# A change to a kernel

A Trainium2 kernel in Tile. Each change is traced through the code before it is run; then its result is given, and at the end why.

## The inputs

From the reference program:

~~~python
D_MODEL = 1024
BATCH = 1
SEQ = 1024
DEPTH = 2
CTX_LEN = 256
GRID_W = 64
N_MIXERS = 3
EPS = 1e-6
D_FF = 4 * D_MODEL
ATTN_HEADS = 8
ATTN_HD = D_MODEL // ATTN_HEADS // 2
ATTN_VD = 2 * ATTN_HD
QK_COLS = ATTN_HEADS * 2 * ATTN_HD
V_COLS = ATTN_HEADS * ATTN_VD
Q_BLOCK = 128
ROPE_BASE = 10000.0
S5_GROUP = 16
S5_GROUPS = D_MODEL // S5_GROUP
S5_STATE = 64
S5_CHUNK = 128
LRU_BW = 256
LRU_WIDTH = ((4 * D_MODEL // 3 + LRU_BW - 1) // LRU_BW) * LRU_BW
LRU_BLOCKS = LRU_WIDTH // LRU_BW
LRU_C = 8.0
CONV_W = 4
CONV_LEFT = 2
kernel_name = "hybrid_diffattn_s5_rglru_ctxprefix"
~~~

The reference program's inputs, by name, type and shape:

~~~text
x: float32 [1, 1024, 1024]
c: float32 [1, 1024]
ctx: float32 [1, 256, 1024]
c_ctx: float32 [1024]
ada_w: float32 [2, 1024, 6144]
ada_b: float32 [2, 6144]
norm_g: float32 [2, 4, 1024]
mlp_w1: float32 [2, 1024, 4096]
mlp_w2: float32 [2, 4096, 1024]
attn_w_qkv: float32 [1, 1024, 3072]
attn_w_o: float32 [1, 1024, 1024]
attn_lambda: float32 [1, 4, 64]
attn_subln: float32 [1, 128]
s5_a_re: float32 [1, 2, 64, 64]
s5_a_im: float32 [1, 2, 64, 64]
s5_b_re: float32 [1, 2, 64, 64, 16]
s5_b_im: float32 [1, 2, 64, 64, 16]
s5_c_re: float32 [1, 2, 64, 16, 64]
s5_c_im: float32 [1, 2, 64, 16, 64]
s5_log_dt: float32 [1, 2, 64]
s5_d: float32 [1, 1024]
s5_w_glu: float32 [1, 1024, 2048]
lru_w_in: float32 [0, 1024, 3072]
lru_conv_w: float32 [0, 4, 1536]
lru_conv_b: float32 [0, 1536]
lru_w_gate: float32 [0, 2, 2, 6, 256, 256]
lru_b_gate: float32 [0, 2, 2, 1536]
lru_a_param: float32 [0, 2, 1536]
lru_w_out: float32 [0, 1536, 1024]
~~~

## The kernel

This version passes the check below. Parts that the changes do not touch are left out, as marked.

~~~python
import numpy as np
import concourse.bass as bass
import concourse.tile as tile
from concourse import mybir
F32 = mybir.dt.float32
F32R = mybir.dt.float32r
I32 = mybir.dt.int32
AF = mybir.ActivationFunctionType
ALU = mybir.AluOpType
AX = mybir.AxisListType
KB = 256
EPS = 1e-6
# ... lines 13 to 46 left out
class Ring:
    def __init__(self, items):
        self.items, self.i = list(items), -1
    def next(self):
        self.i += 1
        return self.items[self.i % len(self.items)]
class Prog:
    def __init__(self, tc, I, out, dbg=None, stop=None):
        self.tc, self.nc, self.I, self.out = tc, tc.nc, I, out
        self.dbg = dbg or (lambda name, ap: None)
        self.stop = stop
        self.bg, self.epi, self.epi_at = [], [], 0
    def dma(self, out, in_):
        return self.nc.sync.dma_start(out=out, in_=in_)
    @staticmethod
    def view(t, off, dims):
        o = int(off * KB)
        return shaped(t[:, o : o + int(np.prod(dims))], dims)
# ... lines 65 to 68 left out
    def hv(self, off, *dims):
        return self.view(self.H, off, dims)
    def wv(self, off, *dims):
        return self.view(self.W, off, dims)
    def bank(self, i, n=512):
        return self.PS[:, i * 512 : i * 512 + n]
    def step(self, n=1):
        while n and self.bg:
            try:
                next(self.bg[0])
                n -= 1
            except StopIteration:
                self.bg.pop(0)
    def drain(self):
        while self.bg:
            self.step()
    def stages(self, fns, gap=None):
        at = max([self.epi_at] + [at + len(f) for at, f in self.epi]) if gap is None else self.epi_at
        self.epi.append((at, list(fns)))
        self.epi_at = at + (gap or 1)
    def advance(self, n=1000):
        while n and self.epi:
            i = min(range(len(self.epi)), key=lambda j: self.epi[j][0])
            at, fns = self.epi[i]
            fns.pop(0)()
            self.epi[i] = (at + 1, fns)
            if not fns:
                self.epi.pop(i)
            n -= 1
    def mm3(self, out, ah, al, bh, bl, first, last, **kw):
# ... lines 99 to 101 left out
        mm(out, al, bh, start=False, stop=last, **kw)
    def split(self, hi, lo, src, lo_eng=None):
        self.nc.scalar.activation(hi, src, AF.Copy)
        (lo_eng or self.nc.vector).tensor_tensor(lo, src, hi.bitcast(F32), ALU.subtract)
# ... lines 106 to 115 left out
    def setup(self):
        nc, I = self.nc, self.I
        c = self.cst
        self.ident = c.tile([128, 128], F32, name="ident")
        self.dma(self.ident, I["ident"])
# ... lines 121 to 126 left out
        rows, rows2, rows3 = self.fv(0, 128), self.fv(0.5, 128)[0:96], self.fv(1, 128)[0:64]
# ... lines 128 to 136 left out
        self.dma(rows[0:8, :], I["c"].rearrange("o (k p) -> (o k) p", p=128))
        self.dma(rows[8:16, :], I["c_ctx"].rearrange("(k p) -> k p", p=128))
        b = self.misc.next()
        nc.tensor.transpose(b[:, 0:16], rows[0:16, :], self.ident[0:16, 0:16])
# ... lines 141 to 144 left out
        self.raw = Ring([self.wv(4 * i, 1024) for i in range(4)] + [self.f0(24.5 + 4 * i, 1024) for i in range(4)])
        self.xs = Ring([self.f0(8.5 + 8 * i, 2, 1024) for i in range(4)] + [self.fv(0, 2, 1024)])
        self.x0 = self.x_load(0, nc.scalar)
        self.quarter0 = [self.ada_quarter_load(0, seg, 0) for seg in (1, 0)]
        self.dma(rows2, I["ada_b"].rearrange("l (s p) -> (l s) p", p=128))
# ... lines 150 to 154 left out
        self.dma(rows3, I["norm_g"].rearrange("l s (k p) -> (l s k) p", p=128))
# ... lines 156 to 158 left out
    def ada(self, l, seg, acc):
        return self.ada_steps(l, seg, acc, self.raw)
    def ada_load(self, w, l, seg, k):
        self.dma(w, self.I["ada_w"][l, 128 * k : 128 * k + 128, 1024 * seg : 1024 * seg + 1024])
    def ada_product(self, w, k, acc):
        for j in range(4):
            self.nc.tensor.matmul(
                acc[32 * j : 32 * j + 32, 0:256], self.scT[:, 2 * k : 2 * k + 32], w[:, 256 * j : 256 * j + 256],
                start=k == 0, stop=k == 7)
    def ada_steps(self, l, seg, acc, raw):
        for k in range(8):
            w = raw.next()
            self.ada_load(w, l, seg, k)
            self.ada_product(w, k, acc)
# ... lines 173 to 188 stand in the diff
    def ada_cols(self, l, seg, acc):
        nc, t = self.nc, self.adat
        for h in range(2):
            nc.tensor.transpose(acc[:, 128 * h : 128 * h + 128], t[:, 128 * h : 128 * h + 128], self.ident)
        m = self.modc[:, l, seg]
        mv = m.rearrange("p m (j h) -> p m j h", h=2)
        nc.vector.tensor_tensor(mv, acc[:, 0:256].rearrange("p (h j r) -> p r j h", h=2, j=4)[:, 0:2], mv, ALU.add)
        if seg in (1, 4):
            nc.vector.tensor_scalar(m, m, 1.0, None, ALU.add)
        if seg in (1, 2, 4, 5):
            g = self.ng[:, l, {1: 0, 2: 1, 4: 2, 5: 3}[seg]]
            nc.vector.tensor_tensor(m, m, bcast(g, 1, 2), ALU.mult)
    def ada_quarter_load(self, l, seg, q):
        ws = [shaped(self.raw.next(), (4, 256)) for _ in range(2)]
        c0 = 1024 * seg + 256 * q
        for i, w in enumerate(ws):
            self.dma(w, self.I["ada_w"][l].rearrange("(k p) n -> p k n", p=128)[:, 4 * i : 4 * i + 4, c0 : c0 + 256])
        return ws
    def ada_quarter(self, ws, l, seg, q, acc):
        nc = self.nc
        for k in range(8):
            for j in range(2):
                nc.tensor.matmul(acc[32 * j : 32 * j + 32, 0:128], self.scT[:, 2 * k : 2 * k + 32],
                                 ws[k // 4][:, k % 4, 128 * j : 128 * j + 128], start=k == 0, stop=k == 7)
        t = self.adat[0:64, 128 * seg : 128 * seg + 128]
        nc.vector.tensor_copy(t, acc[0:64, 0:128])
        nc.tensor.transpose(acc[:, 0:64], t, self.ident[0:64, 0:64])
        m = self.modc[:, l, seg, :, 2 * q : 2 * q + 2]
        nc.vector.tensor_tensor(m, acc[:, 0:64].rearrange("p (j r) -> p r j", j=2)[:, 0:2], m, ALU.add)
        if seg == 1:
            nc.vector.tensor_scalar(m, m, 1.0, None, ALU.add)
            nc.vector.tensor_tensor(m, m, bcast(self.ng[:, l, 0, 2 * q : 2 * q + 2], 1, 2), ALU.mult)
    def ada_half_load(self, ws, l, seg, half):
        c0 = 1024 * seg + 512 * half
        for kk, w in enumerate(ws):
            self.dma(w, self.I["ada_w"][l].rearrange("(k p) n -> p k n", p=128)[:, 2 * kk : 2 * kk + 2, c0 : c0 + 512])
    def ada_half_products(self, ws, l, seg, half, acc):
        nc = self.nc
        for k in range(8):
            for j in range(4):
                nc.tensor.matmul(acc[32 * j : 32 * j + 32], self.scT[:, 2 * k : 2 * k + 32],
                                 ws[k // 2][:, k % 2, 128 * j : 128 * j + 128], start=k == 0, stop=k == 7)
# ... lines 231 to 233 left out
        m = self.modc[:, l, seg, :, 4 * half : 4 * half + 4]
        nc.vector.tensor_tensor(m, acc.rearrange("p (j r) -> p r j", j=4)[:, 0:2], m, ALU.add)
        if seg in (1, 4):
            nc.vector.tensor_scalar(m, m, 1.0, None, ALU.add)
        if seg in (1, 2, 4, 5):
            g = self.ng[:, l, {1: 0, 2: 1, 4: 2, 5: 3}[seg], 4 * half : 4 * half + 4]
            nc.vector.tensor_tensor(m, m, bcast(g, 1, 2), ALU.mult)
    def rows_out(self, l, acc):
        nc = self.nc
        nc.tensor.transpose(acc[0:96, 0:128], self.modc[:, l].rearrange("p s m k -> p (s m k)"), self.ident)
        t = self.adat[0:96, 0:128]
        nc.vector.tensor_copy(t, acc[0:96, 0:128])
        self.dma(self.rowd[l].rearrange("s m (k p) -> (s m k) p", p=128), t)
        yield
    def row_bc(self, dst, l, seg, m):
        self.dma(dst, self.rowd[l, seg, m].partition_broadcast(128))
    def tile_dma(self, dram, i, slot, store=False):
# ... lines 251 to 254 left out
        for sh in range(4):
            s = slot[32 * sh : 32 * sh + 32]
# ... lines 257 to 260 left out
    def pair_dma(self, dram, pair, slot, eng=None):
# ... lines 262 to 264 left out
        for sh in range(4):
            (eng or self.nc.sync).dma_start(out=slot[32 * sh : 32 * sh + 32].rearrange("p a b -> p (a b)"), in_=src[sh])
# ... lines 267 to 272 left out
    def to_feature(self, tiles, A, B, hi, lo, banks, tmps, k, eng=None, act=False, whole=False):
# ... lines 274 to 276 left out
        for i, t in enumerate(tiles):
# ... lines 278 to 287 left out
    def x_load(self, g, eng=None):
        xs = [self.xs.next() for _ in self.PAIRS[g]]
# ... lines 290 to 293 left out
        tiles = []
# ... lines 295 to 300 left out
    def phase_v(self):
        nc, I = self.nc, self.I
        tmps = [Ring([v(o, 512), v(o + 2, 512)]) for v, o in ((self.fv, 0), (self.wv, 12), (self.wv, 12))]
        self.hT = self.hgroups()
        A, B = self.modc[:, 0, 1], self.modc[:, 0, 0]
# ... lines 306 to 311 left out
        def load(ring, nb, order=range(4)):
            raws = [ring.next() for _ in order]
# ... lines 314 to 334 left out
        tiles = [self.v_norm(self.x0)]
        acc = self.bank(5)
# ... lines 337 to 340 left out
        self.raw = Ring([self.wv(4 * i, 1024) for i in range(3)])
        self.bg = [self.interleave([self.ada(0, seg, acc) for seg in (2, 3, 4)] + [self.rows_out(0, acc)],
                                   [self.s5_prep()])]
# ... lines 344 to 355 left out
        raws = load(Ring([self.f0(32.5, 1024), self.f0(36.5, 1024)]), 1, (3, 2))
# ... lines 357 to 377 left out
        for _ in queries:
            pass
    def proj_weights(self, h, T):
        wq = self.I["attn_w_qkv"][0].rearrange("(k p) n -> p k n", p=128)
        raw = shaped(self.raw.next(), (8, 128))
# ... lines 383 to 420 left out
    def lam_setup(self):
        nc, I = self.nc, self.I
# ... lines 423 to 436 left out
        self.dma(st[:, 7:8], I["attn_subln"].rearrange("o e -> e o"))
# ... lines 438 to 442 left out
    def scores(self, u, Q, K):
        mm = self.nc.tensor.matmul
        def tiles(qs, *parts):
            for n, (i, j) in enumerate(self.TERMS):
                for c, k0, k1, o in parts:
                    rows = slice(64 * c, 64 * c + 64)
                    mm(self.PS[:, o : o + k1 - k0], Q[rows, i, qs], K[j][rows, k0:k1], start=n == 0, stop=n == 2)
# ... lines 450 to 501 left out
    def w_evac(self, tb, hi, lo, direct):
        nc = self.nc
        if direct:
            nc.scalar.activation(hi, tb, AF.Copy)
            nc.vector.tensor_tensor(lo, tb, hi.bitcast(F32), ALU.subtract)
        else:
# ... lines 508 to 511 left out
            nc.gpsimd.tensor_tensor(lo, t, hi.bitcast(F32), ALU.subtract)
# ... lines 513 to 516 left out
    def b_start(self):
        self.rq, self.rs, self.rc = self.fv(0, 512), self.fv(2, 512), self.fv(4, 512)
        self.cosT, self.sinT = self.wv(8, 1024), self.wv(12, 1024)
        self.raw = Ring([self.wv(0, 1024), self.wv(4, 1024)])
# ... lines 521 to 524 left out
        self.dma(self.cosT, self.I["cos_t"])
        self.dma(self.sinT, self.I["sin_t"])
        post = []
        for split, T in zip(splits, (1, 0)):
            split(0)
            wt = split(1)
            for g in (2, 0, 1):
                products, rest = self.proj_group(0, T, g, wt)
                for f in products:
                    f()
                for f in post:
                    f()
                rest[0]()
                post = rest[2:]
# ... lines 539 to 544 stand in the diff
        p1 = self.view(self.F1, 10, (1280,))
        self.wraw = Ring([self.view(self.F1, 15 + 2 * i, (512,)) for i in range(3)])
        o = self.fv(6, 256)
        sq = self.adat
        self.raw = Ring([self.wv(0, 1024)])
        Kr = Ring([self.view(self.R1, 5 * i, (1280,)) for i in range(4)])
        Vr = Ring([self.rv(36 + 5 * i, 10, 128) for i in range(3)] + [self.view(self.R1, 20, (10, 128))])
# ... lines 552 to 568 left out
        def values(h, pair):
            V = loaded[h, "v"]
            last = 2 if pair == 0 else 10
            for kt in range(last):
                self.mm3(pb[:, 0:256], V[0][:, kt], V[1][:, kt], self.wT[0][:, kt], self.wT[1][:, kt],
                         kt == 0, kt == last - 1)
# ... lines 575 to 591 left out
        nob, nrb = self.wv(4, 256), self.wv(5, 256)
        nhi, nlo = self.wv(6, 256).bitcast(F32R), self.wv(7, 256).bitcast(F32R)
# ... lines 594 to 603 left out
        def norm_pair(h, pair):
# ... lines 605 to 607 left out
            for j, t in enumerate((nhi, nlo)):
                self.dma(self.on[h, j, :, 256 * pair : 256 * pair + 256], t.bitcast(F32))
        cols7 = ((2, 0), (0, 0), (0, 256), (1, 0), (1, 256))
        buf6 = [(nob, nrb), (self.wv(6, 256), self.wv(7, 256))]
# ... lines 612 to 638 left out
        wsums, wt6 = Ring([self.wv(0, 512), self.wv(2, 512)]), []
        wregs = [(self.view(t, x, (2, 512)), self.view(t, x + 4, (2, 512))) for t, x in ((self.R1, 0), (self.R, 8), (self.R, 36))]
        wraw6 = [shaped(self.wv(x, 1024), (2, 512)) for x in (0, 8, 12)]
        def wload6(j):
            wo = self.I["attn_w_o"][0].rearrange("(k p) n -> p k n", p=128)
# ... lines 644 to 679 left out
        prev, todo, sums, post, tail, run7 = None, [], [], [], [], []
        split = self.proj_weights(1, 1)
        split(0)
        wts = {1: split(1)}
        def next_post():
            f = post.pop(0) if post else None
            if f:
                f()
        ready = []
# ... lines 689 to 694 stand in the diff
                front = n < 72
                groups = []
                pv = todo.pop(0)[1:] if todo and todo[0][0] == n else None
                late = pv and pv[1]
                parts = 3 if prev and prev[1] else 1 if prev else 0
                if front and n - 6 >= 9 and (n - 6) % 9 < 5 and (n - 6) // 9 < 7:
                    for x in {0: (0, 1), 4: ()}.get((n - 6) % 9, ((n - 6) % 9 + 1,)):
# ... lines 702 to 704 left out
                if front:
# ... lines 706 to 717 left out
                    if h < 7:
                        groups = [self.proj_group(h + 1, *a, wts[a[0]], self.bank(4) if u == 0 and i == 0 else None)
                                  for i, a in enumerate(self.AHEAD.get(u, ()))]
# ... lines 721 to 736 left out
                fills = [[], [], []]
                if h >= 7 and groups:
                    fills = [groups[0][0][i : i + 2] for i in (0, 2, 4)]
                elif groups:
                    fills = [groups[-1][0][i:j] for i, j in (((0, 4), (4, 8), (8, 8)) if u == 3 else ((0, 3), (3, 6), (6, 8)))]
                if h < 7 and u in (2, 5, 7):
# ... lines 743 to 748 stand in the diff
                    if part < parts:
                        tb = pb[:, 256:512] if part == 1 else self.bank(7 if part == 2 and not groups else 5)
                        t = self.w_part(prev[1], prev[2], part, tb)
                        ready.append((*t, part == 0))
                    if not late or part == 2:
                        evac()
# ... lines 755 to 762 left out
                    if part == 0:
                        todo7, run7 = run7, []
                        for f in todo7:
                            f.pop(0)()
                            if f:
                                run7.append(f)
                    if part == (2 if n < 73 else 0):
                        while sums and sums[0][0] <= n:
                            sums.pop(0)[1]()
                    for f in fills[part]:
                        f()
                if pv:
                    pair_out(*pv)
                    sums.append((n + 1, lambda a=pv: pair_sums(*a)))
                    if pv[0] == 7:
                        tail.append((n + 1, pv[1]))
# ... lines 779 to 789 left out
                if front and u % 2 == 0:
                    todo.append((n + 2, h, pair))
# ... lines 792 to 801 left out
                if n == 72:
                    self.raw = Ring([self.wv(8, 1024), self.wv(12, 1024)])
# ... lines 804 to 814 left out
                if tail and tail[0][0] == n:
                    run7.append(list(norm7(tail.pop(0)[1])))
# ... lines 817 to 837 left out
    def s5_prep(self):
        nc, I = self.nc, self.I
        v = nc.vector
        tt, ts = v.tensor_tensor, v.tensor_scalar
        fv = self.f0
        sm = Ring([fv( 0.25 * i, 64) for i in range(18)])
        flat = lambda n: I[n][0].rearrange("d g p -> (d g) p")
# ... lines 845 to 847 left out
        self.dma(ld[:, 0:1], I["s5_log_dt"].rearrange("o d g -> (d g) o"))
# ... lines 849 to 869 left out
        for _ in range(2):
# ... lines 871 to 916 left out
        r1, T, tmp = fv(8.5, 16, 2, 64), fv(16.5, 128, 32), fv(6.5, 8, 64)
# ... lines 918 to 958 left out
        T = fv(23.5, 128, 34)
# ... lines 960 to 991 left out
    def s5_tables(self, o, w, acc):
        nc, I = self.nc, self.I
        v, tt = nc.vector, nc.vector.tensor_tensor
# ... lines 995 to 1021 left out
        def transposes(i):
# ... lines 1023 to 1027 left out
            X = shaped(self.recd[q % 16][:, 768 * d : 768 * d + 768], (4, 192))
# ... lines 1029 to 1097 left out
    def wo_load(self, kk, nb):
        raw = shaped(self.raw.next(), (2, 512))
# ... lines 1100 to 1102 left out
    def phase_c(self):
        nc, I = self.nc, self.I
# ... lines 1105 to 1110 left out
        A, B = self.modc[:, 0, 4], self.modc[:, 0, 3]
# ... lines 1112 to 1144 left out
        raws = self.wo_raws
        for nb in range(2):
            wt = []
            for kk in range(4):
# ... lines 1149 to 1151 left out
                raw, hi, lo = raws.pop(0) if raws else self.wo_load(kk, nb), wr.next(), wr.next()
# ... lines 1153 to 1173 left out
    def second_group(self, feature, tmps, off, last=False):
        raw = {}
        def one(k):
            raw[k] = feature(k, tmps)
        def sums(k):
            tt, b11 = self.nc.vector.tensor_tensor, [t[:, k].bitcast(F32) for t in self.hT[0]]
# ... lines 1180 to 1187 left out
            if last:
                b21 = [t[:, k + 4].bitcast(F32) for t in self.hT[0]]
# ... lines 1190 to 1194 left out
    def blocks(self):
        B = {}
# ... lines 1197 to 1202 left out
    def last_sum(self, B, tmps):
        tt = self.nc.vector.tensor_tensor
        for k in range(4):
            t = tmps.next()
            b21, t2 = ([x[:, k].bitcast(F32) for x in B[n]] for n in ("B21", "T2"))
# ... lines 1208 to 1215 left out
    def halves(self, src, slot):
        self.split(slot[:, 0], slot[:, 1], src)
        return slot
    def load1(self, l, f, ring):
        w1 = self.I["mlp_w1"][l].rearrange("(k p) n -> p k n", p=128)
        raws = [ring.next() for _ in range(2)]
        for c, r in enumerate(raws):
            self.dma(shaped(r, (4, 128)), w1[:, 4 * c : 4 * c + 4, 128 * f : 128 * f + 128])
        return raws
# ... lines 1225 to 1230 left out
    def pair_weights(self, raws, put, s, blocks_first, alone=False):
        tt = self.nc.vector.tensor_tensor
        (a11, a12), (a21, a22) = raws
        w = {} if alone else {"A11": put(a11)}
        if blocks_first:
            w["A12"], w["A21"], w["A22"] = put(a12), put(a21), put(a22)
        tt(s, a21, a22, ALU.add)
        w["S1"] = put(s)
        tt(a21, a11, a21, ALU.subtract)
        tt(a11, s, a11, ALU.subtract)
        w["S2"] = put(a11)
        tt(s, a12, a11, ALU.subtract)
        w["S4"], w["S3"] = put(s), put(a21)
        if alone:
            w["A22"] = put(a22)
        elif not blocks_first:
            w["A12"], w["A22"] = put(a12), put(a22)
        return w
    def pair_products(self, w, B, mb, tmps, emit, act=False):
        nc = self.nc
        banks = {n: mb.next() for n in "PQR"}
        kept = dict(zip(("A11", "S1", "S2"), tmps))
        sums = {"S4": ("S2", 0, 1), "S3": ("S1", 1, 1), "A12": ("A11", 0, 0)}
        alone = "P1" in w
        for n, x, bank in self.PRODUCTS:
            b = banks[bank]
            if alone and n == "A11":
                for j in range(2):
                    nc.tensor.matmul(b, self.identr, w["P1"][:, j], start=j == 0, stop=j == 1, skip_group_check=True)
                continue
            if alone and n == "A12":
                continue
            self.product(b, w[n], B[x], n in ("A11", "S1", "A12"), True, skip_group_check=True)
# ... lines 1264 to 1277 left out
    def load2(self, l, f, r, h, lo):
        self.dma(r, self.I["mlp_w2"][l, 128 * f : 128 * f + 128])
        self.split(h, lo, r)
        return h, lo
    def down(self, y, acc, hid, w, first, parts=1):
        nc = self.nc
        for nb in range(2):
            n = slice(512 * nb, 512 * nb + 512)
            for j, (h, lo) in enumerate(hid):
# ... lines 1287 to 1296 left out
    def mlp0_head(self):
        B = self.B = self.blocks()
        raw, ring = Ring([self.wv(8 + 2 * i, 512) for i in range(4)]), Ring([self.rv(48 + 4 * i, 2, 512) for i in range(4)])
        mb = Ring([self.bank(i) for i in (4, 7, 0, 1, 2, 3)])
        tmps = Ring([self.fv(32 + 2 * i, 512) for i in range(4)])
        for gs in ((2, 0), (1,)):
            if 1 in gs:
                self.advance()
            for f in range(self.HEAD):
                w = [self.halves(r, ring.next()) for r in self.load1(0, f, raw)]
# ... lines 1307 to 1312 left out
                    self.advance(2)
        self.last_sum(B, tmps)
    KINDS = ("A11", "S1", "S2", "S4", "S3", "A12", "A22")
    CONV = 8
    def mlp0_up(self):
        B, fu = self.B, lambda off, *dims: self.view(self.FU, off, dims)
# ... lines 1319 to 1350 stand in the diff
                                  lambda src: self.halves(src, ring.next()), fu(27.5, 512), True)
            A = fu(10 * (p % 2), 2, 2, 640)
            for j in range(2):
                b = mb.next()[:, 0:256]
                self.conventional(b, (w[f"A{j + 1}1"], w[f"A{j + 1}2"]), B, 2)
                c = A[:, j, :, 512:640]
                self.square(c, b.rearrange("p (g c) -> p g c", g=2))
                if conv:
                    self.dma(self.hidd[2][2 * p + j].rearrange("p (g c) -> p g c", g=2), c)
# ... lines 1360 to 1366 stand in the diff
                else:
                    a = A[:, j, gr]
                    if (j, gr) != (0, 1):
                        store({(0, 0): "A11", (1, 0): "A12", (1, 1): "A22"}[j, gr], p, a)
                    while later:
                        later.pop(0)()
                    if (j, gr) == (1, 1):
                        def s1(p=p, A=A, t=st.next()):
                            s1.t = t
                            tt(t, A[:, 0, 1], A[:, 1, 1], ALU.add)
                            store("S1", p, t)
                        emit.s1 = s1
                        later.append(s1)
                    elif (j, gr) == (0, 0):
                        def s23(p=p, A=A, t=st.next(), s1=emit.s1):
                            tt(A[:, 0, 1], A[:, 0, 0], A[:, 0, 1], ALU.subtract)
                            store("S3", p, A[:, 0, 1])
                            tt(t, s1.t, A[:, 0, 0], ALU.subtract)
                            store("S2", p, t)
                        emit.t2 = s23.__defaults__[2]
                        later.append(s23)
                    elif (j, gr) == (1, 0):
                        def s4(p=p, A=A, t=st.next(), t2=emit.t2):
# ... lines 1390 to 1396 stand in the diff
        while later:
            later.pop(0)()
        self.drain()
    def mlp0_start(self):
        h = lambda off, n: self.hv(off, n)
        rd = lambda off, n: self.view(self.RD, off, (n,))
        self.w2a = [(h(x, 1024), h(x + 4, 1024)) for x in (0, 16, 64, 72)]
        self.w2b = [(rd(24 + 8 * j, 1024), rd(28 + 8 * j, 1024)) for j in range(4)]
# ... lines 1405 to 1411 stand in the diff
        self.w2 = {}
        n = (16 - self.CONV // 2) // 2
        first, rest = range(n), range(n, 2 * n)
        self.segs = []
        for x, y in (("A11", "A12"), ("S2", "S4"), ("S3", "S1")):
            self.segs += [(x, first), (y, first), (x, rest), (y, rest)]
# ... lines 1418 to 1432 stand in the diff
        for i in range(3):
            self.op_load(i)
        self.op_prepare()
    def op_load(self, i):
        if i >= len(self.ops):
            return
        (k, q), r = self.ops[i], self.oraw[i]
        self.dma(r[:, 0:640], self.Hd[self.KINDS.index(k)][q])
        src = {"S1": (0, 0), "S3": (0, 1), "S2": (1, 1), "A22": (1, 0)}.get(k)
        if src:
            b = self.Td[q, src[0]]
            h = src[1]
        else:
            f = self.CONV + 2 * q + (k != "A11")
            b = self.I["mlp_w2"][0, 128 * f : 128 * f + 128]
            h = int(k == "S4")
        self.dma(r[:, 640:1152], b[:, 512 * h : 512 * h + 512])
    def op_prepare(self):
        while self.ready < len(self.ops):
            i = self.ready
            if any(x is self.slot[i] for x in self.busy):
                return
            self.split(self.slot[i][:, 0:1152], self.slot[i][:, 1152:2304], self.oraw[i])
            self.busy.append(self.slot[i])
            self.op_load(i + 3)
            self.ready += 1
    def op_product(self, b, i, t, first, last):
        assert i < self.ready
        hi, lo = self.slot[i][:, 0:1152], self.slot[i][:, 1152:2304]
        tk = slice(128 * t, 128 * t + 128)
        self.mm3(b, hi[:, tk], lo[:, tk], hi[:, 640:1152], lo[:, 640:1152], first, last, skip_group_check=True)
# ... lines 1464 to 1468 left out
    def mlp0_blocks(self):
        X, Y = [self.bank(i) for i in (4, 5, 6, 7, 0)], Ring([self.bank(i) for i in (1, 2)])
# ... lines 1471 to 1473 left out
        into = {"A11": ("11",), "A12": ("11",), "S2": ("12",), "S4": ("12",), "S1": ("12", "22"), "S3": ("22",), "A22": ("21",)}
        seen, i, u = set(), 0, 0
        tail = [lambda j=j: self.load_w2(6, j) for j in range(4)]
        tail += [lambda g=g, j=j: self.load_hid(6, g, j) for g in (2, 0, 1) for j in range(4)]
        def out(k, t, b):
            for n in into[k]:
                self.op_out(C[n][t], b, (n, t) not in seen)
# ... lines 1481 to 1491 stand in the diff
                    for t in range(5):
                        self.op_product(X[t], i, t, i == 0, q == 2 * len(self.segs[0][1]) - 1)
                        if q == 2 * len(self.segs[0][1]) - 1:
                            out(k, t, X[t])
                    self.busy = [x for x in self.busy if x is not self.slot[i]]
                    i += 1
                    unit()
                    u += 1
            else:
                n = len(r)
                for t in range(5):
                    b = Y.next()
                    for j in range(n):
                        self.op_product(b, i + j, t, j == 0, j == n - 1)
                        if t == 4:
                            self.busy = [x for x in self.busy if x is not self.slot[i + j]]
# ... lines 1508 to 1511 left out
        for f in tail:
            f()
    def load_w2(self, q, j):
        bufs = self.w2b if q == 6 else self.w2a
        self.w2.setdefault(q, []).append(self.load2(0, 4 * (q - 6) + j, self.wraw2.next(), *bufs[j]))
    def hid_at(self, q, g):
        if (q, g) == (7, 0):
            return [(self.view(self.RD, 4 * j, (512,)), self.view(self.RD, 4 * j + 2, (512,))) for j in range(4)]
        return self.hid[0 if (q, g) == (7, 1) else g]
    def load_hid(self, q, g, j=None):
        for j in range(4) if j is None else (j,):
# ... lines 1523 to 1526 left out
    def mlp0_group(self, q, g, after):
        for n, i in enumerate(self.G_TILES[g]):
# ... lines 1529 to 1553 left out
    def mlp0_rows(self, m):
        rows = [self.wv(12, 1024)] + [self.view(self.RW, 4 * i, (1024,)) for i in range(2)] if m else [self.wv(x, 1024) for x in (0, 4, 8)]
        for t, (l, seg) in zip(rows, ((0, 5), (1, 1), (1, 0))):
            self.row_bc(t, l, seg, m)
        self.m0rows = rows
# ... lines 1559 to 1564 left out
    def m0_buffers(self, i):
        u, rd = lambda x: self.view(self.U, x, (1024,)), lambda x: self.view(self.RD, x, (1024,)).bitcast(F32)
        if 4 <= i < 8:
            w = {4: lambda: u(52), 5: lambda: u(56), 6: lambda: self.wv(12, 1024), 7: lambda: u(48)}[i]()
            return self.hv((32, 36, 48, 52)[i - 4], 1024).bitcast(F32), w
        x = {8: lambda: rd(16), 9: lambda: rd(20), 0: lambda: rd(16), 1: lambda: rd(20)}
# ... lines 1571 to 1578 left out
    def m0_tile(self, i):
        nc = self.nc
        v, pool = nc.vector, nc.gpsimd
        G, A, B = self.m0rows
# ... lines 1583 to 1613 left out
    def s5(self):
        nc = self.nc
        v, act, pool, mm = nc.vector, nc.scalar, nc.gpsimd, nc.tensor.matmul
        U = self.u_view()
# ... lines 1618 to 1628 left out
        slots = []
# ... lines 1630 to 1654 left out
        def inputs(n, d):
            X = slots[n % 2][0] if n else shaped(x_first, (2, 4, 192))
# ... lines 1657 to 1689 left out
        def outputs(n):
            X, W1, T, W2, _ = slots[n % 2]
# ... lines 1692 to 1787 left out
    def glu(self):
        nc, I = self.nc, self.I
# ... lines 1790 to 1792 left out
        for _ in self.rows_out(1, self.bank(3)):
# ... lines 1794 to 1798 left out
        self.raw = Ring([self.wv(4 * i, 1024) for i in range(4)])
        self.hT = self.gT
        spare = [self.hv(64 + 4 * i, 1024).bitcast(F32) for i in range(4)]
        for g in range(2):
            for nb in range(4):
                wt = []
                for kk in range(4):
                    raw, hi, lo = self.raw.next(), wr.next(), wr.next()
# ... lines 1807 to 1826 left out
    def glu_done(self, g, y1, G, xs, tmps, tb):
        nc = self.nc
        A, B = self.modc[:, 1, 4, 0], self.modc[:, 1, 3, 0]
# ... lines 1830 to 1843 left out
        tiles = range(4 * g, 4 * g + 4)
# ... lines 1845 to 1851 left out
        self.second_group(feature, Ring([self.fv(x, 512) for x in (40, 36, 38, 32, 34)]), 0, True)
    RUNS = ((0, True), (1, True), (0, False), (1, False), (0, False), (1, True), (0, False))
    ALONE = 8
    def mlp1_up(self):
        nc = self.nc
        slots = [self.rv(x, 2, 512) for x in (56, 60, 64, 68, 72, 48, 52)] + [self.hv(64 + 4 * i, 2, 512) for i in range(4)]
# ... lines 1858 to 1864 left out
        B = self.blocks()
# ... lines 1866 to 1902 left out
        B = self.blocks()
# ... lines 1904 to 1923 left out
        self.slots = Ring([self.hv(64 + 4 * i, 2, 512) for i in range(4)] + [self.hv(4 * i, 2, 512) for i in range(16)])
        self.araw, self.braw = (Ring([self.wv(x + o, 512) for x in (0, 4, 8, 12)]) for o in (0, 2))
        self.ops, self.raws = {}, {}
# ... lines 1927 to 1934 left out
    def mlp1_load(self, s):
        n, fp = divmod(s, 16)
# ... lines 1937 to 1947 left out
        self.raws[s] = a, b
    def mlp1_prep(self, s):
        n, fp = divmod(s, 16)
        a, b = self.raws.pop(s)
        tt = self.nc.gpsimd.tensor_tensor
# ... lines 1953 to 1961 left out
        self.ops[s] = self.halves(a, self.slots.next()), self.halves(b, self.slots.next())
    def mlp1_down(self):
        nc = self.nc
        v, act = nc.vector, nc.scalar
        self.K = [[self.view(k, 2 * j, (512,)) for j in range(16)] for k in (self.K1, self.K3)]
        C = [self.view(self.F5, 4 * i, (1024,)) for i in range(8)]
        lo, hi = slice(0, 512), slice(512, 1024)
        self.slots.items += [self.view(self.R5, 12 + 4 * i, (2, 512)) for i in range(2)]
        self.end = [self.view(self.R5, 4 * i, (1024,)).bitcast(F32) for i in range(3)]
        self.xs = Ring(self.end[1:])
        def products(s, t):
            n, fp = divmod(s, 16)
            a, w = self.ops[s]
            bank, new = self.RUNS[n]
            tk = slice(128 * t, 128 * t + 128)
            self.mm3(self.sets[bank][t], a[:, 0, tk], a[:, 1, tk], w[:, 0], w[:, 1], new and fp == 0, fp == 15,
# ... lines 1978 to 1985 left out
        for s in range(112):
            n, fp = divmod(s, 16)
# ... lines 1988 to 1997 left out
            if n < 6 or fp < 8:
                for t in range(4):
                    products(s, t)
                    if fp == 15:
                        evac(n, t)
            if n == 6 and fp in (0, 2, 4, 6):
                self.mlp1_done(fp // 2, C[fp // 2], None)
        for t in range(4):
            self.mlp1_done(4 + t, C[4 + t], self.sets[0][t], lambda t=t: [products(104 + q, t) for q in range(8)])
    def mlp1_done(self, t, y, b, late=None):
# ... lines 2008 to 2016 left out
        first = y[:, hs[0]] if b is None else b
# ... lines 2018 to 2031 left out
    def run(self):
        tc = self.tc
        pool = lambda name, **kw: tc.tile_pool(name=name, bufs=1, reuse_waits="tile", **kw)
        with pool("cst") as self.cst, pool("psp", space=bass.MemoryType.PSUM) as psp, \
# ... lines 2036 to 2047 left out
            self.hidd = [dt(f"hidd{g}", self.CONV, 128, n) for g, n in enumerate(self.G_TOK)]
            self.Hd = [dt(f"Hd{i}", 16 - self.CONV // 2, 128, 640) for i in range(7)]
            self.Td = dt("Td", 16 - self.CONV // 2, 2, 128, 1024)
            self.Ad = [dt(f"Ad{i}", 16, 128, 512) for i in range(7)]
            self.phd, self.ptd = dt("phd", 128, 128), drp.tile([128, 13 * KB], I32, name="ptd")
# ... lines 2053 to 2056 left out
            self.H = hp.tile([128, 80 * KB], F32R, name="H")
            self.W = hp.tile([128, 16 * KB], F32, name="W")
            self.raw = Ring([self.wv(4 * i, 1024) for i in range(4)])
            self.misc = Ring([self.bank(i) for i in range(6, 8)])
            with pool("r0") as rp, pool("fc") as cp:
                self.R, self.F = rp.tile([128, 59 * KB], F32R, name="R0"), cp.tile([128, 8 * KB], F32, name="FC")
                with pool("f0") as fp:
                    self.F0 = fp.tile([128, 41 * KB], F32, name="F0")
                    self.f0 = lambda off, *dims: self.view(self.F0, off, dims)
# ... lines 2066 to 2073 stand in the diff
                        self.dbg(f"oT{g}{j}", self.oT[g][j].bitcast(F32))
                if self.stop == "B":
                    return
            with pool("rt") as rp:
                self.R = rp.tile([128, 64 * KB], F32R, name="RT")
                with pool("f2") as fp:
                    self.F = fp.tile([128, 56 * KB], F32, name="F2")
# ... lines 2081 to 2086 left out
                with pool("r3") as rp, pool("fu") as fp:
                    self.R3, self.FU = rp.tile([128, 20 * KB], F32R, name="R3"), fp.tile([128, 38 * KB], F32, name="FU")
                    self.mlp0_up()
            with pool("fd", side="right") as fp:
                self.F = fp.tile([128, 56 * KB], F32, name="FD")
                with pool("rd") as rp:
                    self.RW, self.RD = rp.tile([128, 10 * KB], F32, name="RW"), rp.tile([128, 56 * KB], F32R, name="RD")
                    self.mlp0_start()
                    self.mlp0_down()
                with pool("u") as up:
                    self.U = up.tile([128, 62 * KB], F32, name="U")
# ... lines 2098 to 2104 left out
            with pool("r4") as rp, pool("f4") as fp:
                self.R, self.F = rp.tile([128, 76 * KB], F32R, name="R4"), fp.tile([128, 46 * KB], F32, name="F4")
# ... lines 2107 to 2111 left out
            with pool("k1") as k1, pool("k3") as k3, pool("f5") as fp, pool("r5") as rp:
                self.K1, self.K3 = k1.tile([128, 32 * KB], F32, name="K1"), k3.tile([128, 32 * KB], F32, name="K3")
                self.F5, self.R5 = fp.tile([128, 32 * KB], F32, name="F5"), rp.tile([128, 20 * KB], F32R, name="R5")
                self.mlp1_down()
    @staticmethod
    def interleave(a, b):
        q = [list(a), list(b)]
        while q[0] or q[1]:
            for x in q:
                while x:
                    try:
                        next(x[0])
                        yield
                        break
                    except StopIteration:
                        x.pop(0)
INS = ["x", "c", "ctx", "c_ctx", "ada_w", "ada_b", "norm_g", "mlp_w1", "mlp_w2", "attn_w_qkv", "attn_w_o",
# ... lines 2129 to 2144 left out
~~~

## The check

Each version is built for the chip and then run in the instruction-level simulator with its race detector on. The run must end, and the outputs must be finite and agree with the reference within bounds. A version can fail by a data race, a semaphore race, a deadlock, NaN or inf, wrong values, a read of memory that it has not written, or a refusal by the build. The simulator fills memory that was never written with NaN and refuses most reads of bytes that still belong to an earlier tile. Tile gives a tile its slot at its first write; tiles of one tag take their slots in the order in which the code first writes them, while other ready work may be reordered; a deadlock over slots is found when the kernel is built.

## Change 1, to the kernel above

~~~diff
--- before.py
+++ after.py
@@ -173,16 +173,22 @@
             yield
         self.ada_end(l, seg, acc)
         yield
-    def ada_late(self, l, seg, acc):
-        w = self.raw.next()
-        self.ada_load(w, l, seg, 0)
-        for k in range(8):
+    def ada_late(self, l, segs, acc):
+        steps = [(seg, k) for seg in segs for k in range(8)]
+        ws = []
+        for i in range(2):
+            ws.append(self.raw.next())
+            self.ada_load(ws[i], l, *steps[i])
+        for i, (seg, k) in enumerate(steps):
             yield
             yield
-            self.ada_product(w, k, acc)
-            if k < 7:
-                self.ada_load(w, l, seg, k + 1)
-        self.ada_end(l, seg, acc)
+            self.ada_product(ws[i], k, acc)
+            if i + 2 < len(steps):
+                ws.append(self.raw.next())
+                self.ada_load(ws[i + 2], l, *steps[i + 2])
+            if k == 7:
+                yield
+                self.ada_end(l, seg, acc)
     def ada_end(self, l, seg, acc):
         self.nc.vector.tensor_copy(self.adat, acc[:, 0:256])
         self.ada_cols(l, seg, acc)
@@ -539,6 +545,30 @@
                 yield
         for f in post:
             f()
+    def t_load(self, m):
+        p, c, rows = self.CONV // 2 + m // 2, m % 2, self.trows[m % 2]
+        for j in range(2):
+            d = self.I["mlp_w2"][0, 128 * (2 * p + j) : 128 * (2 * p + j) + 128].rearrange("p (h n) -> p h n", h=2)
+            self.dma(rows[j], d[:, :, 256 * c : 256 * c + 256])
+    def t_event(self, n):
+        m, e = n // 2, n % 2
+        last = 2 * (16 - self.CONV // 2)
+        g = self.nc.gpsimd.tensor_tensor
+        if e == 0 and 0 < m <= last:
+            p, c, rows = self.CONV // 2 + (m - 1) // 2, (m - 1) % 2, self.trows[(m - 1) % 2]
+            for j in range(2):
+                d = self.Td[p - self.CONV // 2, j].rearrange("p (h n) -> p h n", h=2)
+                self.dma(d[:, :, 256 * c : 256 * c + 256], rows[j])
+        if m < last:
+            (b11, b12), (b21, b22) = ((r[:, 0], r[:, 1]) for r in self.trows[m % 2])
+            if e == 0:
+                g(b11, b12, b11, ALU.subtract)
+                g(b12, b22, b12, ALU.subtract)
+            else:
+                g(b22, b22, b11, ALU.subtract)
+                g(b21, b21, b22, ALU.subtract)
+                if 0 < m < last - 1:
+                    self.t_load(m + 1)
     def phase_b(self):
         nc, mm = self.nc, self.nc.tensor.matmul
         p0 = Ring([self.view(self.F1, 5 * i, (1280,)) for i in range(2)])
@@ -689,6 +719,8 @@
         def evac():
             while ready:
                 self.w_evac(*ready.pop(0))
+        self.t_load(0)
+        self.t_load(1)
         with self.manual():
             for n in range(72 + 5):
                 h, u = units[n] if n < 72 else (8, 9)
@@ -743,6 +775,7 @@
                     for f in fills[0]:
                         f()
                     fills = fills[1:] + [[]]
+                self.t_event(n)
                 if pv:
                     values(*pv)
                 for part in range(3):
@@ -1319,32 +1352,14 @@
         raw = Ring([self.wv(2 * i, 512) for i in range(8)])
         ring = Ring([self.rv(48 + 4 * i, 2, 512) for i in range(4)] + [self.view(self.R3, 4 * i, (2, 512)) for i in range(5)])
         acc, mb = self.bank(3), Ring([self.bank(i) for i in (0, 1, 2, 4, 5, 6, 7)])
-        self.raw = Ring([fu(29.5, 1024)])
-        self.bg = [self.ada_late(0, 5, acc), self.rows_out(0, acc)] + [self.ada_late(1, seg, acc) for seg in (0, 1)]
+        self.raw = Ring([fu(x, 1024) for x in (29.5, 33.5)])
+        self.bg = [self.ada_late(0, (5,), acc), self.rows_out(0, acc), self.ada_late(1, (0, 1), acc)]
         self.bg.append(self.rows_out(1, acc))
         st = Ring([fu(20 + 2.5 * i, 640) for i in range(3)])
-        rows = fu(33.5, 2, 256), fu(35.5, 2, 256)
-        tt, g = self.nc.vector.tensor_tensor, self.nc.gpsimd.tensor_tensor
+        tt = self.nc.vector.tensor_tensor
         later = []
         def store(n, p, t):
             self.nc.scalar.dma_start(out=self.Hd[self.KINDS.index(n)][p - self.CONV // 2], in_=t)
-        def row_sums():
-            (b11, b12), (b21, b22) = ((r[:, 0], r[:, 1]) for r in rows)
-            g(b11, b12, b11, ALU.subtract)
-            g(b12, b22, b12, ALU.subtract)
-            g(b22, b22, b11, ALU.subtract)
-            g(b21, b21, b22, ALU.subtract)
-        def rows_store(p, c):
-            for j in range(2):
-                d = self.Td[p - self.CONV // 2, j].rearrange("p (h n) -> p h n", h=2)
-                self.nc.scalar.dma_start(out=d[:, :, 256 * c : 256 * c + 256], in_=rows[j])
-        def rows_load(p, c):
-            for j in range(2):
-                d = self.I["mlp_w2"][0, 128 * (2 * p + j) : 128 * (2 * p + j) + 128].rearrange("p (h n) -> p h n", h=2)
-                self.dma(rows[j], d[:, :, 256 * c : 256 * c + 256])
-        def row_event(p, e):
-            if p < 15:
-                (lambda: rows_load(p + 1, e // 3), row_sums, lambda: rows_store(p + 1, e // 3))[e % 3]()
         for p in range(self.HEAD // 2, 16):
             conv = 2 * p < self.CONV
             w = self.pair_weights([self.load1(0, 2 * p + j, raw) for j in range(2)],
@@ -1360,7 +1375,6 @@
                 self.step()
                 while later:
                     later.pop(0)()
-                row_event(p, j)
             def emit(j, gr, t):
                 if conv:
                     self.hid_out(2 * p + j, gr, t)
@@ -1390,7 +1404,6 @@
                             tt(t, A[:, 1, 0], t2, ALU.subtract)
                             store("S4", p, t)
                         later.append(s4)
-                row_event(p, {(0, 1): 2, (1, 1): 3, (0, 0): 4, (1, 0): 5}[j, gr])
                 self.step()
             x = lambda j, gr: A[:, j, gr, 0:512]
             self.pair_products(w, B, mb, [x(0, 0), x(1, 1), x(0, 1), x(1, 0)], emit, True)
@@ -1405,7 +1418,7 @@
         self.hid = [[(h(x, 512), h(x + 2, 512)) for x in xs] for xs in ((8, 12, 24, 28), (32, 36, 48, 52))]
         self.hid.append([(h(x, 256), h(x + 1, 256)) for x in (40, 42, 44, 46)])
         self.hraw = Ring([self.hv(56 + 2 * i, 512).bitcast(F32) for i in range(3)])
-        self.wraw2 = Ring([self.wv(8 + 4 * i, 1024) for i in range(2)])
+        self.wraw2 = Ring([self.wv(8 + 4 * i, 1024) for i in range(2)] + [self.view(self.RW, 4.5 * i, (1024,)) for i in range(2)])
         self.yacc = [self.fv(4 * i, 1024) for i in range(10)]
         self.yb = Ring([self.PS[:, x : x + 1024] for x in (2048, 3072, 0)])
         self.bg = [self.s5_phases(40), self.s5_tables(40, 0, self.bank(3))]
@@ -1418,15 +1431,18 @@
         self.segs.append(("A22", range(2 * n)))
         self.ops = [(k, q) for k, r in self.segs for q in r]
         slots = [h(71, 2304), rd(0, 2304), rd(9, 2304), h(62, 2304)] + [rd(9 * i, 2304) for i in range(2, 6)]
-        ends = [slots[i] for i in (1, 2, 3, 0)]
         slots += [h(x, 2304) for x in (17, 8, 26, 35, 44, 53)]
+        n0 = len(self.ops) - 2 * n
+        self.slot = [slots[i % 14] for i in range(n0)] + [slots[(3, 0, 1)[i % 3]] for i in range(2 * n)]
+        self.slot[n0 - 6 :n0] = [slots[i] for i in (10, 11, 12, 13, 5, 6)]
         raws = [self.wv(8, 1152)] + [self.view(self.RW, 4.5 * i, (1152,)) for i in range(2)]
-        spare, self.oraw = h(0, 1152).bitcast(F32), []
-        n0 = len(self.ops) - 2 * n
-        self.slot = [slots[i % 14] if i < n0 else ends[i % 4] for i in range(len(self.ops))]
-        last = raws + [spare]
-        for k, q in self.ops:
-            r = next(x for x in last if x is not spare or k in ("S1", "S2", "S3", "A22"))
+        spare, ends = h(0, 1152).bitcast(F32), [rd(9 + 4.5 * i, 1152).bitcast(F32) for i in range(3)]
+        self.oraw, last = [], raws + [spare]
+        for i, (k, q) in enumerate(self.ops):
+            if k == "A22":
+                self.oraw.append(([spare] + ends)[i % 4])
+                continue
+            r = next(x for x in last if x is not spare or k in ("S1", "S2", "S3"))
             last = [x for x in last if x is not r] + [r]
             self.oraw.append(r)
         self.busy, self.ready = [], 0
@@ -1481,11 +1497,11 @@
                 seen.add((n, t))
         def unit():
             self.op_prepare()
-            if self.ops[min(i, len(self.ops) - 1)][0] == "A22" and self.ready == len(self.ops):
-                for _ in range(3):
-                    if tail:
-                        tail.pop(0)()
-            self.step(2 if u % 4 == 0 else 1)
+            if i > len(self.ops) - 2 * len(self.segs[0][1]):
+                for f in tail[:2]:
+                    f()
+                del tail[:2]
+            self.step(1 + u % 2)
         for k, r in self.segs:
             if k in ("A11", "S2", "S3", "A22"):
                 for q in r:
@@ -2066,8 +2082,10 @@
                     self.setup()
                     self.lam_setup()
                     self.phase_v()
-                with pool("r1") as rp, pool("f1") as fp:
+                with pool("r1") as rp, pool("f1") as fp, pool("tw") as tp:
                     self.R1, self.F1 = rp.tile([128, 25 * KB], F32R, name="R1"), fp.tile([128, 21 * KB], F32, name="F1")
+                    tw = [tp.tile([128, 4 * KB], F32, name=f"tw{i}") for i in range(2)]
+                    self.trows = [[self.view(t, 2 * j, (2, 256)) for j in range(2)] for t in tw]
                     self.phase_b()
                 for g in range(3):
                     for j in range(2):
~~~

### Trace

1. Hunks, in order.
- `ada_late`: takes a list of segments and double-buffers weights from `self.raw`; accumulates in `acc`.
- `t_load`, `t_event`: new; load, combine and store tiles of `mlp_w2` through `self.trows` into `Td`.
- `phase_b`: `t_load(0)`, `t_load(1)` before the loop, `t_event(n)` in each of 77 trips.
- `mlp0_up`: `self.raw` is fu(29.5) and fu(33.5); four generators in `self.bg`; the row work and `g` are removed.
- `mlp0_start`: `wraw2` gains two RW buffers; new slot order and raw buffers for the A22 operands.
- `mlp0_blocks`: tail starts at i > 72, two per unit; `step(1 + u % 2)`.
- `run`: pool `tw`, two 4 KiB tiles.

2. `ada_late(1, (0, 1), acc)`: 16 steps. Loads 0 and 1 take both buffers. Trip i=0 multiplies `ws[0]`, then loads `ws[2]` into that buffer, after its reader in code order. Trip 7 ends segment 0: load 9 is issued, one yield, then `ada_end`. Trip 8 has `start=True` (k=0) two yields later. Does it overwrite bank 3 before it is copied? `ada_end` has already traced its reads, and Tile orders the write after them. The last trip, i=15, loads nothing, and `ws[15]` was appended at i=13. Segment 5 of layer 0 finishes before `rows_out(0, acc)`, since `step` only uses `bg[0]`.

3. Bounds in FU: 33.5 + 4 = 37.5 of 38 KiB; the scratch `fu(27.5, 512)` ends at 29.5. The old `rows` occupied 33.5 to 37.5 and are gone. No remaining helper in the printed part of `mlp0_up` uses `g` or `row_event`. `self.drain()` still finishes the list. `mb` omits bank 3.

4. `t_event` by hand, with `CONV // 2` = 4 and `last` = 24.
- n=0 (m=0, e=0): b11, b12 formed in `trows[0]`. n=1: b22, b21; no load, as m=0.
- n=2 (m=1): stores tile 0 from `trows[0]` to `Td[0]`, c=0; first half of tile 1. n=3: second half, then `t_load(2)` into `trows[0]`, traced after the store reading it.
- n=24 (m=12): stores tile 11 from `trows[1]` (p=9, c=1). n=25 loads tile 13 there.
- n=45 (m=22) loads tile 23. n=47 (m=23) loads none, since 23 < 23 is false. n=48 (m=24) stores tile 23 to `Td[11]`. Later trips do nothing.
All 12 × 2 × 2 parts of `Td` are written. The four subtractions keep the old order, with in-place operands between e=0 and e=1 of the same m.

5. Is a load able to overtake the store that reads its buffer? Both go through sync, and the Trainium skill (DMA: Bandwidth & Descriptors) says that a queue does not order dependent DMAs; the completion semaphore does. Tile tracks the write-after-read on the `tw` tile and emits that wait. The store likewise waits for GpSimd. Operands are fp32 in SBUF, legal for GpSimd, with no cast in the DMA. Could sync and GpSimd wait in a circle? Load m, subtractions m, store m, load m+2 run forwards in code order, so no wait points backwards. The body of `manual` is left out; DMAs such as those of `norm_pair` are issued in this phase as well.

6. Is `Td` written before its readers? `op_load` reads it, after phase B; Tile tracks the DRAM tile. `self.trows` is assigned before `phase_b()`. The names `tw0` and `tw1` differ, as do the names given to `dt`, so the two tiles do not contend for one slot.

7. Space in phase B: H 81920 + W 16384 + R0 60416 + FC 8192 + R1 25600 + F1 21504 + tw 8192 = 222208 bytes per partition, plus common pools. During `mlp0_up`: 81920 + 16384 + RT 65536 + R3 20480 + FU 38912 = 223232, with the same common pools. That phase already builds and is 1024 bytes larger, so the new total fits.

8. Operand order in `mlp0_start`: n=6, 84 operands, n0=72. Slots are `i % 14` up to 65; operands 66 to 71 use indices 10, 11, 12, 13, 5, 6; operands 72 to 83 cycle 3, 0, 1. Index 5 last held operand 61 and index 6 operand 62; both are in S3 rest (60 to 65), finished singly with `unit()` after each. So operands 70 and 71 are prepared before S1 rest needs all six. Operands 72, 73, 74 use slots of 59, 56, 57, freed with S1 first (54 to 59). Operand 75 reuses index 3 after 72, and the `unit()` following 72 prepares it. The assertion `i < self.ready` holds.

9. The new `ends` lie at RD 9 to 22.5, inside slot index 2 (RD 9 to 18) and index 4 (RD 18 to 27), and `busy` does not see that overlap. Is a live operand overwritten? Operand 73 loads at the preparation of 70, which requires operand 61 done. Index 2 last held 58 and index 4 held 60, both done earlier. Operand 74 loads at 71, 75 at 72. Later slots are RD 0 to 9, 27 to 45 and H, disjoint from `ends`. Operand 77 loads `ends[0]` at the preparation of 74, after 73 was split. Closed.

10. The spare: from operand 48 the rotation is spare, r2, r0, r1, so 68 uses spare and 69, 70, 71 use r2, r0, r1. Operand 72 (72 % 4 = 0) loads spare at the preparation of 69, after 68 was split. 76 loads it at 73, after 72. All 1152 columns are written by the two DMAs before the split.

11. Early tail: first at i=73, after all S1 operands are used. `load_w2(6, j)` writes RD 24 to 56: above `ends`, above index 1, and the slots 4 to 7 there are finished. The hidden loads use H 8 to 56 and staging H 56 to 62; A22 slots are H 62 to 80 and RD 0 to 9, with the spare at H 0 to 4.5. `wraw2` covers W 8 to 16 and RW 0 to 4 and 4.5 to 8.5; its former raws were last split at operand 71. Twelve units of two exceed the 16 entries; `del tail[:2]` keeps the same list.

12. RW is shared with `mlp0_rows(1)`, whose call site is left out. Its three rows are W 12 and RW. In the passing version `load_w2(7, 3)` wrote W 12, so those rows could not be live across it; now `load_w2(7, 2)` and `(7, 3)` write RW. A conflict would need the rows loaded between two of these loads; nothing printed does that.

13. `step(1 + u % 2)` only moves the s5 generators earlier; their bank 3 is outside X (4, 5, 6, 7, 0) and Y (1, 2).

14. No fault was found. The riskiest access is the load into `ends`, unseen by `busy`; it closes on `[slots[i] for i in (10, 11, 12, 13, 5, 6)]`, which makes operand 70 wait for 61. Residual doubt is on the left-out call of `mlp0_rows` and on `manual`. The forecast is a pass.

Verdict before the run: it passes the check (chance of passing: 86 in 100).

### Result

The version passed the check. It also gave the right result on a Trainium2 chip.

## Why change 1 passed

A near version deadlocked:

~~~text
DeadlockException: Deadlock detected!
Tile tw0_1845 (needed by I-1862, InstDMACopy from kernel.py::60) is waiting for a slot of tag 'tw0' (without tag= or offset=, a tile's tag is its name) of pool 'tw' (bufs=1); all of that tag's slots are held by tw0_1844.
Tile tw1_1847 (needed by I-1864, InstDMACopy from kernel.py::60) is waiting for a slot of tag 'tw1' (without tag= or offset=, a tile's tag is its name) of pool 'tw' (bufs=1); all of that tag's slots are held by tw1_1846.
If the tiles on a line above must be live at the same time, raise bufs= for their tag or give some of them another tag.
  line 2159, in kernel: with tile.TileContext(nc, **TILE_KW) as tc:
~~~

From that version to this one:

~~~diff
--- before.py
+++ after.py
@@ -2085,6 +2085,6 @@
                 with pool("r1") as rp, pool("f1") as fp, pool("tw") as tp:
                     self.R1, self.F1 = rp.tile([128, 25 * KB], F32R, name="R1"), fp.tile([128, 21 * KB], F32, name="F1")
-                    self.trows = [[self.view(tp.tile([128, 4 * KB], F32, name=f"tw{i}"), 2 * j, (2, 256)) for j in range(2)]
-                                  for i in range(2)]
+                    tw = [tp.tile([128, 4 * KB], F32, name=f"tw{i}") for i in range(2)]
+                    self.trows = [[self.view(t, 2 * j, (2, 256)) for j in range(2)] for t in tw]
                     self.phase_b()
                 for g in range(3):
~~~

The easiest place to break was the buffer behind `self.trows`. `t_load(0)` writes `rows[0]` and then `rows[1]`, and `t_event(0)` reads both, so both halves must be live together. The pool has `bufs=1`, and a tile without a tag takes its name as tag.

`tw = [tp.tile([128, 4 * KB], F32, name=f"tw{i}") for i in range(2)]` makes one tile per name, and `self.view(t, 2 * j, (2, 256))` cuts both halves from it.

The near version called `tp.tile` inside the loop over `j`: two tiles named `tw0` and two named `tw1`. The message says `tw0_1845` waits for the only slot, held by `tw0_1844`, and the same for `tw1_1847` and `tw1_1846`. I-1862 and I-1864 are likely the `j = 1` DMAs of `t_load(0)` and `t_load(1)`. The first tile cannot be released, because some of its readers in `t_event`, such as `g(b12, b22, b12, ALU.subtract)`, also need the second. The rule is in the message: tiles that must be live together need more `bufs` or another tag.

The other risk, `ends` lying over slots that `busy` does not compare, holds: operand 73 loads when operand 70 is prepared, and 70 waits for 61, after 58 and 60 are used.

The trace in hindsight. The forecast was right. Step 6 met the deciding place, "so the two tiles do not contend for one slot", though it did not say that each tile serves both halves; step 14 ranked `ends` as riskier, and steps 8 and 9 close that correctly.

Step 13 is false: "only moves the s5 generators earlier". At u=0 the new `step(1 + u % 2)` takes 1 where the old line took 2; totals are equal after u=1 and u=2, the new one leads by one after u=3, they are equal again after u=4 (7 each), and the new one leads from u=5.

Step 12 rested on the unseen call of `mlp0_rows`, and step 5 on the unseen body of `manual`. The pass settles both doubts for the simulator; the chip run gave the right result.

To carry over. When a change adds SBUF tiles whose tag has one slot (`bufs=1`), count how often `tile()` runs per tag (the name, where no tag is given), nested comprehensions included: two tiles of one such tag that must be live together deadlock, while two views of one tile do not.
